# A change to a kernel

A Trainium2 kernel in raw Bass. Each change is traced through the code before it is run; then its result is given, and at the end why.

## The inputs

From the reference program:

~~~python
D_MODEL = 1024
BATCH = 1
SEQ = 256
DEPTH = 2
HEAD_DIM = 64
A_Q_HEADS = 8
A_KV_HEADS = 2
A_BLOCK = 128
WINDOW = 128
ROPE_THETA = 10000.0
B_HEADS = 8
GRID_W = 64
NA_MAX_KH = 8
NA_KW = 16
NA_QBLOCK_W = 16
NA_SPAN_W = 2 * NA_KW
A_Q_DIM = A_Q_HEADS * HEAD_DIM
A_KV_DIM = A_KV_HEADS * HEAD_DIM
B_DIM = B_HEADS * HEAD_DIM
ATTN_IN = A_Q_DIM + 2 * A_KV_DIM + 3 * B_DIM
ATTN_OUT = A_Q_DIM + B_DIM
SSM_D_INNER = 2 * D_MODEL
SSM_HEAD_DIM = 64
SSM_HEADS = SSM_D_INNER // SSM_HEAD_DIM
SSM_GROUPS = 8
SSM_STATE = 128
SSM_CONV = 5
SSM_CHUNK = 128
SSM_CONV_DIM = SSM_D_INNER + 2 * SSM_GROUPS * SSM_STATE
SSM_IN = SSM_D_INNER + SSM_CONV_DIM + 2 * SSM_HEADS
D_FF = 4 * D_MODEL
DN_ALPHA = (2 * DEPTH) ** 0.25
DN_BETA = (8 * DEPTH) ** -0.25
LN_EPS = 1e-5
RMS_EPS = 1e-5
NEG_INF = -1e30
N_ATTN_LAYERS = (DEPTH + 1) // 2
N_SSM_LAYERS = DEPTH // 2
MIX_WIDTH = D_MODEL
CONV_CH = MIX_WIDTH // 2
CONV_GROUPS = 8
CONV_K = 31
DIFF_WIDTH = MIX_WIDTH - CONV_CH
D_FF_2 = 2816
def setup_inputs(seed=0):
    out = dict(first_inputs(seed))
    for name, value in second_inputs(seed + 1).items():
        if name != "x":
            out[name + "_2"] = value
    return out
def setup_inputs(seed=0):
    import zlib
    import numpy as np
    out = dict(_drawn_inputs(seed))
    spreads = {}
    factors = {'attn_sink': 8.0,
     'attn_rpb': 8.0,
     'ssm_conv_b': 4.026,
     'ssm_D': 4.839,
     'ffn1_norm_2': 4.919,
     'mix_norm_2': 2.914,
     'conv_norm_2': 20.475,
     'q_norm_2': 6.886,
     'k_norm_2': 7.37,
     'lambda_q2_2': 6.746,
     'lambda_k2_2': 3.6,
     'subln_norm_2': 18.095,
     'ffn2_norm_2': 6.152,
     'conv_b_2': 5.845,
     'lambda_q1_2': 5.435}
    for name, (base, spread) in spreads.items():
        noise = np.random.default_rng([zlib.crc32(name.encode()), seed]).standard_normal(out[name].shape)
        drawn = base * np.exp(spread * noise) if base else spread * noise
        out[name] = __import__('jax').numpy.asarray(drawn.astype(out[name].dtype))
    for name, factor in factors.items():
        out[name] = (out[name] * factor).astype(out[name].dtype)
    return out
~~~

## The kernel

This version passes the check below. Parts that the changes do not touch are left out, as marked.

~~~python
from contextlib import ExitStack
import math
import numpy as np
import concourse.bass as bass
from concourse import mybir
F32 = mybir.dt.float32
F32R = mybir.dt.float32r
ACT = mybir.ActivationFunctionType
ALU = mybir.AluOpType
AX = mybir.AxisListType
P = 128
T = 256
# ... lines 13 to 26 left out
DI = 2 * D
# ... lines 28 to 75 left out
LN_NAMES = ["ln1_0", "ln2_0", "ln1_1", "ffn1_0"]
LN_COUNT = {n: i + 1 for i, n in enumerate(LN_NAMES)}
# ... lines 78 to 86 left out
for _n, _w in (("ident", P), ("rot", P), ("dup0", P), ("rdup0", P), ("dup1", P), ("rdup1", P),
# ... lines 88 to 93 left out
def shape_constants():
# ... lines 95 to 100 left out
    put("ident", eye)
# ... lines 102 to 154 left out
def two_blocks(nc, A, out):
    with ExitStack() as ctx:
        def sb(name, shape, dt=F32):
            return ctx.enter_context(nc.sbuf_tensor(name, shape, dt))
        def sem(name):
            return ctx.enter_context(nc.semaphore(name))
# ... lines 161 to 174 left out
        ident = sb("ident", [P, P])
# ... lines 176 to 191 left out
        pg = ctx.enter_context(nc.psum_tensor("pg", [P, 4, 512], F32))
        class Carve:
            def __init__(self, at=0):
                self.at = at
            def __call__(self, *shape):
# ... lines 197 to 202 left out
                elif len(shape) == 3:
# ... lines 204 to 240 left out
        xs = cv(TT, DI)
# ... lines 242 to 310 left out
        def turn_out(name, b):
            if name in by_columns:
                return (pg[:, 2, :], pg[:, 3, :], acc[:, 0, :], acc[:, 2, :])[b]
            return pg[:, b % 4, :]
# ... lines 315 to 375 left out
        turned = sem("turned")
        gained = sem("gained")
# ... lines 378 to 389 left out
        rope_done = sem("rope_done")
        score_done = sem("score_done")
        score_taken = sem("score_taken")
        max_ready = sem("max_ready")
        exp_done = sem("exp_done")
        p_ready = sem("p_ready")
        pT_done = sem("pT_done")
        pt_ready = sem("pt_ready")
        pv_done = sem("pv_done")
        ot_hi = sem("ot_hi")
        ot_ready = sem("ot_ready")
        act_done = sem("act_done")
        h32_ready = sem("h32_ready")
        h_hi = sem("h_hi")
        h_sum = sem("h_sum")
        gate_lo = sem("gate_lo")
        gate_sum = sem("gate_sum")
        gate_taken = sem("gate_taken")
        rstd_ready = sem("rstd_ready")
        rstd_spread = sem("rstd_spread")
        rb_ready = sem("rb_ready")
        up_lo = sem("up_lo")
        h_ready = sem("h_ready")
        stored = sem("stored")
        dt_sum = sem("dt_sum")
        dt_soft = sem("dt_soft")
        dt_ready = sem("dt_ready")
        dt_ln = sem("dt_ln")
        g_ready = sem("g_ready")
        sums_ready = sem("sums_ready")
        decay_turned = sem("decay_turned")
        decay_ready = sem("decay_ready")
        sel_ready = sem("sel_ready")
        conv_done = sem("conv_done")
        conv_silu = sem("conv_silu")
        first_tile = sem("first_tile")
        xsT_done = sem("xsT_done")
        xs_ready = sem("xs_ready")
        z_ready = sem("z_ready")
        cb_done = sem("cb_done")
        skip_ready = sem("skip_ready")
        diff_done = sem("diff_done")
        e_ready = sem("e_ready")
        e_sum = sem("e_sum")
        m_ready = sem("m_ready")
        head_done = sem("head_done")
        y_gated = sem("y_gated")
        y_added = sem("y_added")
        y_stat = sem("y_stat")
        y_moved = sem("y_moved")
# ... lines 440 to 445 stand in the diff
        rel_sum = sem("rel_sum")
        rel_row = sem("rel_row")
        rel_out = sem("rel_out")
        gate_raw = sem("gate_raw")
        mix_rstd = sem("mix_rstd")
        mix_spread = sem("mix_spread")
        mix_rb = sem("mix_rb")
        gate_ready = sem("gate_ready")
        u_ready = sem("u_ready")
        qk_sq = sem("qk_sq")
        qk_sum = sem("qk_sum")
        qk_std = sem("qk_std")
        qk_rstd = sem("qk_rstd")
        qk_exp = sem("qk_exp")
        qk_spread = sem("qk_spread")
        qk_ready = sem("qk_ready")
        v_ready = sem("v_ready")
        sc2_done = sem("sc2_done")
        sc2_taken = sem("sc2_taken")
        mx2_ready = sem("mx2_ready")
        ex2_done = sem("ex2_done")
        mix_ready = sem("mix_ready")
        mixT_done = sem("mixT_done")
        mixT_ready = sem("mixT_ready")
        o2_done = sem("o2_done")
        osq_std = sem("osq_std")
        o2_norm = sem("o2_norm")
        oT_done = sem("oT_done")
        o2_hi = sem("o2_hi")
        o2_ready = sem("o2_ready")
        cconv = sem("cconv")
        diag_ready = sem("diag_ready")
        pe_conv = sem("pe_conv")
        csq = sem("csq")
        csum = sem("csum")
        cstd = sem("cstd")
        crstd = sem("crstd")
        cspread = sem("cspread")
        cnorm = sem("cnorm")
        c_hi = sem("c_hi")
        c_ready = sem("c_ready")
        def at(base, it, per):
            return base if it is None else base + it * per
        def head_pair(n):
            c = 2 * ((n - 4) // 2)
            return K2[:, c:c + 2, :].rearrange("p c t -> p (c t)")
        def padded_queries(n, m):
            c = 2 * ((n - 4) // 2)
            return Q2[m * HD:(m + 1) * HD, m, c:c + 2, :].rearrange("p c t -> p (c t)")
        class Link:
# ... lines 496 to 522 left out
        def _(sp):
# ... lines 524 to 568 left out
            for n, c in enumerate(SSM_COLS):
                if n == DT_AT:
                    load(U_SSM + n, v_ssm[:, :, c:c + 64], width=KC * 64)
                elif n > DT_AT:
# ... lines 573 to 592 left out
        def _(pool):
# ... lines 594 to 667 left out
            for g in range(SG):
                b = g % 2
                pool.wait_ge(xs_ready, g + 1)
                for h in range(g * GH, (g + 1) * GH):
                    pool.wait_ge(e_ready, 2 * h + 2)
                    e = E[:, h % 4, 0:4:3, :]
                    pool.tensor_tensor(e, e, E[:, h % 4, 4:6, :], ALU.add).then_inc(e_sum, 1)
                    t = h % GH
                    if t < TT:
                        if g >= 2 and t == 0:
                            pool.wait_ge(y_gated, g - 1)
                        xg = xs[:, t, g * U:g * U + U].rearrange("p (h e) -> p h e", h=GH)
                        ds = d_skip[:, g * GH:(g + 1) * GH]
                        pool.tensor_tensor(xD[b][:, t, :].rearrange("p (h e) -> p h e", h=GH), xg,
                                           ds.unsqueeze(2).broadcast_to([P, GH, HD]), ALU.mult).then_inc(skip_ready, 1)
            pool.wait_ge(norm_ready, NORM_AT["ln1_1"] + 2)
            pool.dma_start(rel[0:BUCKETS, :], A["rel_bias_2"]).then_inc(lam_in, 16)
            for i, n in enumerate(("lambda_q1_2", "lambda_q2_2")):
                pool.dma_start(lam_q[:, 2 * i:2 * i + 2, :], A[n].unsqueeze(0).broadcast_to([P, DEPTH, HD])) \
                    .then_inc(lam_in, 16)
            for i, n in enumerate(("lambda_k1_2", "lambda_k2_2")):
                pool.dma_start(lam_k[:, 2 * i:2 * i + 2, :], A[n].unsqueeze(0).broadcast_to([P, DEPTH, HD])) \
                    .then_inc(lam_in, 16)
            pool.wait_ge(h_ready, HG_MLP[1] + 3)
            settle(2, "ln1_1")
            rows_load(3)
            pool.wait_ge(rel_row, 1)
            pool.dma_start(rel_dram, rvec[0:DH, :]).then_inc(rel_out, 16)
            pool.wait_ge(rel_out, 16)
            for h in range(DH):
                for off, k0, n in ((128, 0, 128), (0, 128, 256)):
                    src = bass.AP(rel_dram.tensor, rel_dram.offset + h * 384 + off, [[1, P], [1, n]])
                    pool.dma_start(rbias[:, h, k0:k0 + n], src).then_inc(bias_in, 16)
            for h in range(DH):
                pool.wait_ge(bias_evac, h + 1)
                if h == 0:
                    pool.wait_ge(const_in, CONST_BLK)
                pool.tensor_tensor(rbias[:, h, :], rbias[:, h, :], blk_const("causal"), ALU.add) \
                    .then_inc(bias_ready, 1)
            for l in range(DEPTH):
                if l == 0:
                    split(U_FFN[0] + 1)
                for u in range(U_MIX[l] + 2, U_MIX_OUT[l] + OUT_UNITS):
                    split(u)
        @block.scalar
        def _(act):
            link = Link(act, act_link)
            def split(u, it=None, per=0):
                if u >= N_UNITS:
                    return
                act.wait_ge(raw_ready[u % RING], at(16 * (u // RING + 1), it, 16 * per // RING))
                if u >= RING:
                    act.wait_ge(unit_done, at(u - RING + 1, it, per))
                act.copy(w_hi[:, u % RING, :], w_raw[:, u % RING, :]).then_inc(hi_ready, 1)
            def turn(name, gain, bias):
                turn_banks(name, gain, bias, 0, TURN_CHUNKS[TURNS.index(name)] // 2)
            def turn_banks(name, gain, bias, b0, b1):
                for b in range(b0, b1):
                    k = TURN_BANK[name] + b
                    act.wait_ge(turned, k + 1)
                    if bias is not None and b >= 2:
                        act.wait_ge(xt_ready, k - 1)
                    for c in range(2):
                        j = 2 * b + c
                        ins = act.activation(op_hi[:, j, :] if bias is None else turn_buf[:, b % 2, c, :],
                                             turn_out(name, b)[:, c * T:(c + 1) * T], ACT.Identity,
                                             scale=1.0 if gain is None else pcol[:, gain + j:gain + j + 1],
# ... lines 735 to 740 stand in the diff
                for t in range(TT):
                    act.wait_ge(var_ready, 2 * (k - 1) + t + 1)
                    act.activation(std[:, t:t + 1], mv[:, t, 1:2], ACT.Sqrt, bias=lnb[:, 0:1]) \
                        .then_inc(std_ready, 1)
                    if t == 0:
                        link(act.activation(part[:, 0:1], mv[:, 0, 0:1], ACT.Identity, scale=-1.0))
                        act.wait_ge(norm_ready, NORM_AT[LN_NAMES[k - 1]] + 1)
                        link(act.activation(part[:, 1:2], part[:, 0:1], ACT.Identity, scale=rstd[:, 0:1]))
                        for a in range(2):
                            cols = slice(a * 512, a * 512 + 512)
                            act.activation(xn[:, 0, cols], X[:, 0, cols], ACT.Identity, scale=rstd[:, 0:1],
                                           bias=part[:, 1:2]).then_inc(norm_first, 1)
            def turn_columns(name, gain, base):
                def square(q):
                    t, a = quarters(True)[q]
                    act.wait_ge(x_new, base + q + 1)
                    link(act.activation(scrap[q], X[:, t, a * 512:(a + 1) * 512].rearrange("p (a n) -> p a n", a=2),
                                        ACT.Square, accum_out=ssum[:, q:q + 1]))
                    if a == 0:
                        link(act.activation(part[:, t:t + 1], ssum[:, q:q + 1], ACT.Identity, scale=1.0 / D,
                                            bias=lnb[:, 1:2]))
                    else:
                        act.activation(std[:, t:t + 1], ssum[:, q:q + 1], ACT.Sqrt, bias=part[:, t:t + 1],
                                       scale=1.0 / D).then_inc(std_ready, 1)
                square(0)
                turn_banks(name, gain, None, 0, 2)
                square(1)
                square(2)
                turn_banks(name, gain, None, 2, 4)
                square(3)
            def rms_tile(t, src_ready, base):
                for a in range(2):
                    q = 2 * t + a
                    act.wait_ge(src_ready, base + q + 1)
                    link(act.activation(scrap[q], X[:, t, a * 512:(a + 1) * 512].rearrange("p (a n) -> p a n", a=2),
                                        ACT.Square, accum_out=ssum[:, q:q + 1]))
                    if a == 0:
                        link(act.activation(part[:, t:t + 1], ssum[:, q:q + 1], ACT.Identity, scale=1.0 / D,
                                            bias=lnb[:, 1:2]))
                act.activation(std[:, t:t + 1], ssum[:, q:q + 1], ACT.Sqrt, bias=part[:, t:t + 1],
                               scale=1.0 / D).then_inc(std_ready, 1)
            def hidden(h, u_in, it=None, per_h=0, per_u=0, b=0):
                act.wait_ge(unit_done, at(u_in + 1, it, per_u))
                act.copy(act_pair, low_half(b)).then_inc(act_done, 1)
            def gate_low(u_in, it=None, per_u=0, b=0):
                act.wait_ge(unit_done, at(u_in + 1, it, per_u))
                act.copy(act_pair, low_half(b)).then_inc(gate_lo, 1)
            def gate_silu(h, it=None, per_h=0):
                act.wait_ge(gate_sum, at(h - HG_FFN[0] + 1, it, per_h))
                act.activation(act_buf[:, :], act_buf[:, :], ACT.Silu).then_inc(act_done, 1)
# ... lines 791 to 873 left out
            act.dma_start(ident[:, :], A["consts"][:, 0:P]).then_inc(ident_in, 16)
# ... lines 875 to 907 left out
            for n in range(A_UNITS):
# ... lines 909 to 918 left out
                elif n == 1:
                    act.copy(q_raw[:, 1, 0:T], bank[:, 0:T])
                    act.copy(q_raw[:, 1, T:2 * T], acc[:, 2, 0:T]).then_inc(attn_evac, 1)
                elif n == 2:
                    act.copy(k_raw, bank[:, 0:T])
                    act.copy(va, bank[:, T:2 * T].rearrange("p (t n) -> p t n", t=TT)).then_inc(attn_evac, 1)
                elif n < 5:
                    act.copy(QT[:, 4 + 2 * (n - 3):6 + 2 * (n - 3), :].rearrange("p c (r x) -> p c r x", x=GRID_W),
                             mirrored(bank, 2)).then_inc(attn_evac, 1)
                elif n < 7:
                    act.copy(KT[:, 2 + 2 * (n - 5):4 + 2 * (n - 5), :], pair).then_inc(attn_evac, 1)
                elif n == 8:
# ... lines 931 to 972 left out
            act.copy(ident_r[:, :], ident[:, :]).then_inc(sel_ready, 1)
# ... lines 974 to 1029 left out
            def squares(g):
                act.wait_ge(y_gated, g + 1)
                for t in range(TT):
                    ins = act.activation(scrap[3].rearrange("p a n -> p (a n)")[:, t * U:(t + 1) * U],
                                         xs[:, t, g * U:g * U + U], ACT.Square, accum_out=ysq[:, t, g:g + 1])
# ... lines 1035 to 1058 left out
            for l in range(DEPTH):
# ... lines 1060 to 1069 left out
                def diag_taps(j):
                    for k in range(DIAGS[j], DIAGS[j + 1]):
                        wc = COL["conv_w"] + l * P + 4 * k + 3
                        ins = act.activation(diag_tap(k), ident[:, :], ACT.Identity, scale=pcol[:, wc:wc + 1])
# ... lines 1074 to 1152 left out
                for t in range(TT):
                    ins = act.activation(cdev[:, t:t + 1], square_sum(t), ACT.Sqrt, bias=lnb[:, 1:2], scale=1.0 / CCH)
                ins.then_inc(cstd, 1)
                link(act.activation(part[:, 0:1], lnb[:, 0:1], ACT.Silu))
                for i, (a, z) in enumerate(((0, 1), (1, 2), (2, 4))):
                    act.wait_ge(cnorm, 3 * l + i + 1)
                    for c in range(a, z):
                        k = COL["conv_norm"] + 4 * l + c
                        ins = act.activation(c32[:, c, :], osq[c // 2][:, c % 2, :], ACT.Silu, scale=pcol[:, k:k + 1])
                    link(ins)
                    act.copy(op_hi[:, 8 + a:8 + z, :], c32[:, a:z, :]).then_inc(c_hi, 1)
                    if i == 0:
                        act.wait_ge(unit_done, u + 10)
                        act.activation(V2[:, 1, :], acc[:, 1, :], ACT.Identity, scale=rstd[:, 1:2]) \
                            .then_inc(v_ready, 1)
                exp_step(4)
                exp_step(5)
                split(o + 2)
                exp_step(6)
                exp_step(7)
                link(act.activation(part[:, 0:1], lnb[:, 0:1], ACT.Sqrt))
                turned_mix(2)
                o2_square(l, 0)
                o2_root(l, 0)
                turned_mix(3)
                o2_high(l, 0)
                split(o + 3)
                o2_square(l, 1)
                o2_root(l, 1)
                o2_high(l, 1)
                for n in range(2, OUT_UNITS):
                    split(U_MIX_OUT[l] + n + 2)
                turn_columns(f"ffn2_{l}", COL["ffn2"] + 8 * l, 4 * (5 + 3 * l))
                swiglu(U_FFN[2 * l + 1], HG_FFN[2 * l + 1])
        @block.vector
        def _(dve):
            link = Link(dve, dve_link)
            def split(u, it=None, per=0):
                if u >= N_UNITS or it is None and by_pool(u):
                    return
                dve.wait_ge(hi_ready, at(u + 1, it, per))
                if it is None and by_pool(u - 1):
                    dve.wait_ge(lo_ready, u)
                s = u % RING
                dve.tensor_tensor(w_lo[:, s, :], w_raw[:, s, :], w_hi[:, s, :].bitcast(F32), ALU.subtract) \
                    .then_inc(lo_ready, 1)
            def turn(name, gain=None, u_next=None):
                turn_banks(name, gain, 0, TURN_CHUNKS[TURNS.index(name)] // 2)
                if u_next is not None:
                    split(u_next)
# ... lines 1203 to 1209 stand in the diff
                    if name in LN_COUNT and b == 0:
                        for c in range(2):
                            if c == 0:
                                dve.wait_ge(half_gained, LN_COUNT[name])
                            else:
                                dve.wait_ge(gained, k + 1)
                            link(dve.tensor_copy(op_hi[:, c, :], turn_buf[:, 0, c, :]))
                            ins = dve.tensor_tensor(op_lo[:, c, :], turn_buf[:, 0, c, :], op_hi[:, c, :].bitcast(F32),
                                                    ALU.subtract)
                            if c == 0:
                                ins.then_inc(half_ready, 1)
                    elif name in LN_COUNT:
                        link(dve.tensor_copy(hi, turn_buf[:, b % 2, :, :]))
                        ins = dve.tensor_tensor(op_lo[:, dst, :], turn_buf[:, b % 2, :, :], hi.bitcast(F32),
# ... lines 1224 to 1229 stand in the diff
                                                           in1=op_hi[:, c, :].bitcast(F32),
                                                           op0=ALU.mult, op1=ALU.subtract)
                            if c == 0:
                                ins.then_inc(y_half, 1)
                    elif gain is None:
                        ins = dve.tensor_tensor(op_lo[:, dst, :], turn_out(name, b).rearrange("p (c t) -> p c t", c=2),
                                                hi.bitcast(F32), ALU.subtract)
                    else:
                        for c in range(2):
                            j = 2 * b + c
                            ins = dve.scalar_tensor_tensor(out=op_lo[:, j, :],
                                                           in0=turn_out(name, b)[:, c * T:(c + 1) * T],
                                                           scalar=pcol[:, gain + j:gain + j + 1],
                                                           in1=op_hi[:, j, :].bitcast(F32),
                                                           op0=ALU.mult, op1=ALU.subtract)
                    ins.then_inc(xt_ready, 1)
            def bank_done(u_last, k, q):
                if q < 3:
                    dve.wait_ge(sum_done, 3 * (k - 1) + q + 1)
                else:
                    dve.wait_ge(unit_done, u_last + 1)
            def rstd_make(k, t):
                dve.wait_ge(std_ready, 2 * (k - 1) + t + 1)
                link(dve.reciprocal(rstd[:, t:t + 1], std[:, t:t + 1]))
            def ln(u_last, k, apply):
                if k > 1:
                    dve.wait_ge(x_settled, 2 * (k - 1))
                for q in range(4):
                    t, a = q // 2, q % 2
                    bank_done(u_last, k, q)
                    x = X[:, t, a * 512:(a + 1) * 512]
                    dve.scalar_tensor_tensor(out=x, in0=x, scalar=ALPHA, in1=acc[:, q, :], op0=ALU.mult,
                                             op1=ALU.add).then_inc(x_new, 1)
                    if q == 2:
                        dve.wait_ge(std_ready, 2 * (k - 1) + 1)
                        dve.reciprocal(rstd[:, 0:1], std[:, 0:1]).then_inc(norm_ready, 1)
                    dve.wait_ge(x_new, 4 * (k - 1) + q + 1)
                    ins = dve.bn_stats(stats[:, t, a, :], x)
                    if a == 1:
                        link(ins)
                        dve.bn_aggr(mv[:, t, :], stats[:, t, :, :].rearrange("p a n -> p (a n)")) \
                            .then_inc(var_ready, 1)
                apply(k, 1)
            def normalise(k, t):
                rstd_make(k, t)
                parts = KC // 2
                w = D // parts
                for i in range(parts):
                    dve.tensor_scalar(xn[:, t, i * w:(i + 1) * w], X[:, t, i * w:(i + 1) * w], mv[:, t, 0:1],
                                      rstd[:, t:t + 1], ALU.subtract, ALU.mult).then_inc(norm_ready, 1)
            def settle(k, t):
                if t == 0:
# ... lines 1282 to 1384 left out
            def xs_evac(dve, j):
                dve.wait_ge(xsT_done, j + 1)
                dve.tensor_copy(xs[:, :, j * U:j * U + U], acc[:, 2 + j % 2, :].rearrange("p (t n) -> p t n", t=TT)) \
# ... lines 1388 to 1563 left out
            def y_add(g):
                dve.wait_ge(head_done, GH * (g + 1))
                dve.wait_ge(skip_ready, TT * (g + 1))
                dve.tensor_tensor(xs[:, :, g * U:g * U + U], acc[:, g % 2, :].rearrange("p (t n) -> p t n", t=TT),
                                  xD[g % 2], ALU.add).then_inc(y_added, 1)
            def y_gate(g):
                dve.wait_ge(y_added, g + 1)
                dve.wait_ge(z_ready, Z_UNITS // 2)
                yg = xs[:, :, g * U:g * U + U]
                dve.tensor_tensor(yg, yg, silz[:, :, g * U:g * U + U], ALU.mult).then_inc(y_gated, 1)
            def y_stats(g, t):
                dve.wait_ge(y_gated, g + 1)
                dve.bn_stats(ystat[:, t, g, :], xs[:, t, g * U:g * U + U]).then_inc(y_stat, 1)
# ... lines 1577 to 1606 left out
            def group_norm(g0, g1):
                for g in range(g0, g1):
                    for t in range(TT):
                        ins = dve.tensor_scalar(xs[:, t, g * U:g * U + U], xs[:, t, g * U:g * U + U],
# ... lines 1611 to 1830 left out
        def _(pe):
# ... lines 1832 to 1861 left out
            def project_fresh(u, fresh):
                take(u)
                for k0, k1 in LN_STEPS:
                    for c in range(2):
                        for k in range(k0, k1):
                            if c == 0 and k == 0:
                                pe.wait_ge(gained, TURN_BANK[fresh] + 1)
                                pe.wait_ge(half_ready, LN_COUNT[fresh])
                            elif c == 0 and (k == 1 or k % 2 == 0):
# ... lines 1871 to 1893 left out
            def project_pair(u, b, it=None, per=0, fresh=None, between=None, halves=False):
                take(u, it, per)
                if fresh in LN_COUNT:
# ... lines 1897 to 1899 left out
                for c, k0, k1 in order:
# ... lines 1901 to 1903 left out
                    for k in range(k0, k1):
                        if fresh in LN_COUNT and c == 0 and k == 0:
                            pe.wait_ge(gained, TURN_BANK[fresh] + 1)
                            pe.wait_ge(half_ready, LN_COUNT[fresh])
                        elif fresh and c == 0 and (k % 2 == 0 or fresh in LN_COUNT and k == 1):
# ... lines 1909 to 1929 left out
                        for t in range(TT):
                            for h in range(2):
                                ins = add(k, t, h)
                else:
                    for q, (t, h) in enumerate(quarters(columns is not None)):
                        for k in range(2):
                            if q == 2 and k == 1 and columns is not None:
                                turn_half(columns, 0)
                            ins = add(k, t, h)
                        if q < 3:
                            ins.then_inc(sum_done, 1)
                ins.then_inc(unit_done, 1)
            def output_part(u, chunk, i, first, last):
                k, t, h = i // 4, i // 2 % 2, i % 2
                ts = slice(t * P, t * P + P)
                o = k * D + h * 512
                return three(acc[:, 2 * t + h, :], wslice(u, o, o + 512),
                             (op_hi[:, chunk + k, ts], op_lo[:, chunk + k, ts]), first and k == 0, last and k == 1,
                             swap=True)
            def turn_chunk(src, j, t):
                o = pg[:, j // 2 % 4, (j % 2) * T + t * P:(j % 2) * T + t * P + P]
                return pe.transpose(o, src[:, t, j * P:(j + 1) * P], ident[:, :])
            def sums_before(name):
                l = int(name[-1])
                return 4 * (3 * l + {"ffn1": 3, "mix": 4, "ffn2": 5}[name[:-2]])
            def turn_half(name, a):
                for b in (2 * a, 2 * a + 1):
                    for t in range(TT):
                        pe.wait_ge(x_new, sums_before(name) + 2 * a + t + 1)
                        for j in (2 * b, 2 * b + 1):
                            o = (j % 2) * T + t * P
                            ins = pe.transpose(turn_out(name, b)[:, o:o + P], X[:, t, j * P:(j + 1) * P], ident[:, :])
                    ins.then_inc(turned, 1)
            def turn(name, src):
                n = TURNS.index(name)
                ready = NORM_AT[name]
                for t in range(TT):
                    for j in range(KC):
                        if name in LN_COUNT and t == 0 and j % 4 == 0:
                            pe.wait_ge(norm_first, 2 * LN_COUNT[name] - 1 + j // 4)
                        if NORM_PARTS[n] > 2 and t == 1 and j % 2 == 0:
                            pe.wait_ge(norm_ready, ready + 2 + j // 2)
                        ins = turn_chunk(src, j, t)
                        if t == 1 and j % 2 == 1:
                            ins.then_inc(turned, 1)
                    if name in LN_COUNT and t == 0:
                        warm(acc[:, 0, :], 3)
            def turn_group(g):
                pe.wait_ge(norm_ready, NORM_AT["y"] + g + 1)
                if g >= 4:
                    pe.wait_ge(xt_ready, TURN_BANK["y"] + g - 3)
                for c in range(2):
                    for t in range(TT):
                        ins = turn_chunk(xs, 2 * g + c, t)
                ins.then_inc(turned, 1)
            def mlp(u0, h0, fresh, between=None, late=None):
                project_pair(u0, FRESH, fresh=fresh)
                if between:
                    between()
                def groups(u1, h1, it=None, first=False, last=False):
                    for j in range(3):
                        if j or last:
                            pe.wait_ge(h32_ready, at(h1 + j, it, 3))
                        project_pair(u1 + 2 * j, 2 if j == 0 and not last else 0, it, 6)
                        pe.wait_ge(h_ready, at(h1 + j, it, 3))
                        if first and between and j == 0:
                            pe.wait_ge(rel_row, 1)
                        output(u1 + 1 + 2 * j, 8, first and j == 0, False, it, 6)
                groups(u0 + 1, h0 + 1, first=True)
                with pe.Fori(0, (G1 - 1) // 3 - 2) as it:
                    groups(u0 + 7, h0 + 4, it)
                if late:
                    late(0)
                groups(u0 + 2 * G1 - 7, h0 + G1 - 3, last=True)
                if late:
                    late(2)
                pe.wait_ge(h_ready, h0 + G1)
                output(u0 + 2 * G1 - 1, 10, False, True)
            def swiglu(u0, h0, fresh, columns=None):
                project_pair(u0, FRESH if fresh in LN_COUNT else 0, fresh=fresh, halves=True,
                             between=(lambda: turn_half(fresh, 1)) if fresh in by_columns else None)
                def spread_rstd():
                    pe.wait_ge(rstd_ready, (h0 - HG_FFN[0]) // G2 + 1)
                    for t in range(TT):
                        ins = pe.matmul(acc[:, 1, t * P:(t + 1) * P], rstd[:, t:t + 1].broadcast_to([P, P]),
                                        ident[:, :], start=True, stop=True)
                    ins.then_inc(rstd_spread, 1)
                late = fresh in LN_COUNT
                project_pair(u0 + 1, 2, between=None if late else spread_rstd)
                def group(u, h, it=None, first=False):
                    if not (first and late):
                        pe.wait_ge(gate_taken, at(h - HG_FFN[0], it, 1))
                    project_pair(u, 0, it, 3, between=spread_rstd if first and late else None)
                    pe.wait_ge(h_sum, at(h, it, 1))
                    project_pair(u + 1, 2, it, 3)
                    pe.wait_ge(h_ready, at(h, it, 1))
                    output(u + 2, 8, first, False, it, 3)
                group(u0 + 2, h0 + 1, first=True)
                with pe.Fori(0, G2 - 3) as it:
                    group(u0 + 5, h0 + 2, it)
                group(u0 + 3 * G2 - 4, h0 + G2 - 1)
                pe.wait_ge(h_ready, h0 + G2)
                output(u0 + 3 * G2 - 1, 10, False, True, columns=columns)
            def warm(bank, n):
                for _ in range(n):
                    pe.matmul(bank, zeros[:, 0:1].broadcast_to([P, P]), zeros[:, 0:1].broadcast_to([P, 512]),
                              start=True, stop=True)
# ... lines 2037 to 2047 left out
            def key_spread(j):
# ... lines 2049 to 2051 left out
                for c in range(2):
                    for t in range(TT):
                        k = (c * TT + t) * 2
                        ins = pe.matmul(spread_bank(j)[:, c * T + t * P:c * T + t * P + P],
                                        hexp[:, j % 2, k * HD:(k + 2) * HD], ident[:, :], start=True, stop=True)
# ... lines 2057 to 2070 left out
            def turn_x(a):
                for t in range(TT):
                    pe.wait_ge(x_in[2 * a + t], 16)
                    for j in range(4 * a, 4 * a + 4):
                        ins = turn_chunk(X, j, t)
                        if t == 1 and j % 2 == 1:
                            ins.then_inc(turned, 1)
# ... lines 2078 to 2099 left out
            def prob_turn(h):
# ... lines 2101 to 2104 left out
                for kt in range(TT):
                    for qt in range(TT):
                        ins = pe.transpose(pg[:, 0, kt * T + qt * P:kt * T + qt * P + P],
                                           prob[:, h % 4, qt, kt * P:kt * P + P], ident[:, :])
                ins.then_inc(pT_done, 1)
            def prob_turn_pair(h):
# ... lines 2111 to 2113 left out
                for g in (h, h + 1):
                    for kt in range(TT):
                        for qt in range(TT):
                            for r in range(2):
                                last = g > h and kt == TT - 1 and qt == TT - 1
                                rows, o = slice(r * HD, r * HD + HD), (g % 2) * T + (kt * TT + qt) * HD
                                ins = pe.transpose(acc[:, 1 + r, o:o + HD],
                                                   prob[rows, g % 4, qt, kt * P:kt * P + P], ident[rows, rows])
# ... lines 2122 to 2137 left out
            def par_turn(b0, b1):
                for b in range(b0, b1):
                    r = ROW_BLOCKS[b]
                    pe.transpose(par_block(b)[:, 0:r], prow[0:r, b, :], ident[0:r, 0:r]).then_inc(par_turned, 1)
            for n in range(A_UNITS):
# ... lines 2143 to 2156 left out
                elif n >= 7:
                    project_wide(u, n - 7, (1, 0), first_tile if n == 8 else None, attn_evac if n == 7 else None, 7,
                                 beside)
                elif n < 2:
# ... lines 2161 to 2261 left out
            for n in range(len(SSM_COLS)):
                u = U_SSM + n
                bank = pg[:, n % 4, :]
                if n >= 4:
                    if n < CONV_UNITS:
                        pe.wait_ge(conv_done, n - 3)
                    elif n > DT_AT:
# ... lines 2269 to 2276 left out
                elif n > DT_AT:
                    project_wide(u, z % 2, (z // 2 % 2 * 2, z // 2 % 2 * 2 + 1))
                elif n == 0:
# ... lines 2280 to 2282 left out
                if n == DT_AT + 7:
                    pe.wait_ge(sums_ready, 1)
                    for t in range(TT):
                        ins = pe.transpose(acc[:, 1, t * 64:t * 64 + 64], dt_a[:, t * P:t * P + P], ident[0:64, 0:64])
                    ins.then_inc(decay_turned, 1)
                if XS_AT <= n < XS_AT + Z_UNITS:
# ... lines 2289 to 2292 left out
                    for t in range(TT):
                        for c in range(2):
                            ins = pe.transpose(acc[:, 2 + j % 2, t * U + c * P:t * U + c * P + P],
                                               xsT[:, j % 2, c, t * P:t * P + P], ident[:, :])
# ... lines 2297 to 2308 left out
                    if h >= 2:
                        pe.wait_ge(e_ready, 2 * (h - 2) + d + 1)
                    g = g_pair[:, :, :, :].rearrange("p t a n -> p (t a n)")[:, (1 - d) * P:(4 - d) * P]
                    pe.matmul(o, select[:, r:r + 1].broadcast_to([P, P]), g, start=True, stop=False)
                    o = o.rearrange("p (a n) -> p a n", n=P)[:, 0:3:2, :]
                    pe.matmul(o, ident_r[:, :], neg_tri[:, d:d + 1, :].broadcast_to([P, 2, P]), start=False,
                              stop=True).then_inc(diff_done, 1)
            def y(h):
                g = h // GH
                e0 = (h % GH) * HD
                pe.wait_ge(m_ready, h + 1)
                if h % GH == 0 and g >= 2:
                    pe.wait_ge(y_gated, g - 1)
                for lt, terms in enumerate((((0, 0), (2, 1)), ((1, 0), (3, 1)))):
                    for i_, (a, st) in enumerate(terms):
                        ins = pe.matmul(acc[:, g % 2, lt * U + e0:lt * U + e0 + HD], E[:, h % 4, a, :],
                                        xs[:, st, h * HD:(h + 1) * HD], start=i_ == 0, stop=i_ == 1)
                ins.then_inc(head_done, 1)
            pe.wait_ge(z_ready, Z_UNITS // 2 - 1)
            pe.wait_ge(xs_ready, 8)
            pe.wait_ge(g_ready, 1)
            pe.wait_ge(sel_ready, 1)
            cb(0)
            diff(0)
            pe.wait_ge(z_ready, Z_UNITS // 2)
            diff(1)
            for h in range(SH):
                if h == 0:
                    warm(acc[:, 3, :], 5)
                if h + 2 < SH:
                    if (h + 2) % GH == 0:
                        cb((h + 2) // GH)
                    diff(h + 2)
                if h == 0:
                    warm(acc[:, 3, :], 5)
                if h == SH - 1:
                    warm(pg[:, 0, :], 4)
                y(h)
            turn_group(0)
            pe.wait_ge(y_added, SG - 1)
            warm(acc[:, 0, :], 3)
            for n in range(DI // U - 1):
                u = U_SSM_OUT + n
                take(u)
                if n == 0:
                    pe.wait_ge(y_half, 1)
                else:
                    pe.wait_ge(xt_ready, TURN_BANK["y"] + n + 1)
                for i in range(8):
                    if n == 0 and i == 1:
                        pe.wait_ge(y_added, SG)
                    if n == 0 and i == 4:
                        pe.wait_ge(xt_ready, TURN_BANK["y"] + 1)
                    if n == 0 and i == 3:
                        turn_group(1)
                    if i == 4 and n + 2 < SG:
                        turn_group(n + 2)
                    ins = output_part(u, 2 * n, i, n == 0, False)
                ins.then_inc(unit_done, 1)
            pe.wait_ge(xt_ready, TURN_BANK["y"] + SG)
            output(U_SSM_OUT + SG - 1, 2 * (SG - 1), False, True)
            warm(pg[:, 3, :], 4)
            turn("ln1_1", xn)
            def distance_bias():
                pe.wait_ge(lam_in, 80)
                pe.wait_ge(const_in, CONST_BLK)
                pe.matmul(acc[0:DH, 0, 0:384], rel[0:BUCKETS, :], blk_const("buckets")[0:BUCKETS, :], start=True,
                          stop=True).then_inc(rel_sum, 1)
            def bias_strips(h0):
                pe.wait_ge(bias_in, 16 * (2 + DH * 2))
                if h0:
                    pe.wait_ge(bias_evac, h0)
                for h in (h0, h0 + 1):
                    pe.matmul(pg[:, 2 + h % 2, 0:384], blk_const("flip"), rbias[:, h, :], start=True, stop=True) \
                        .then_inc(bias_flipped, 1)
            mlp(U_MLP[1], HG_MLP[1], "ln1_1", distance_bias, bias_strips)
            for l in range(DEPTH):
                if l == 0:
                    pe.wait_ge(bias_evac, DH)
                    warm(pg[:, 3, :], 4)
                    turn("ffn1_0", xn)
                swiglu(U_FFN[2 * l], HG_FFN[2 * l], f"ffn1_{l}", f"mix_{l}")
                def score2(s):
                    h, m = s // 2, s % 2
                    if s < 2:
                        pe.wait_ge(qk_sq, 4 * l + 1 + s)
                    else:
                        pe.wait_ge(sc2_taken, 8 * l + s - 1)
                    if s % DH == 0:
                        pe.wait_ge(qk_ready, 2 * l + s // DH + 1)
                    pe.matmul(pg[:, s % 2, 0:P], Q2[:, m, h, 0:P], K2[:, h, 0:P], start=True, stop=True)
                    pe.matmul(pg[:, s % 2, P:384], Q2[:, m, h, P:T], K2[:, h, :], start=True, stop=True) \
                        .then_inc(sc2_done, 1)
                def mix_turn(h):
                    k = DH * l + h
                    pe.wait_ge(mix_ready, k + 1)
                    if h == 0:
                        pe.wait_ge(qk_std, 4 * l + 4)
                    if k >= 1:
                        pe.wait_ge(mixT_ready, k)
                    for o in (0, P, 2 * P):
                        ins = pe.transpose(pg[:, 2, o:o + P], pmix[:, k % 2, o:o + P], ident[:, :])
                    ins.then_inc(mixT_done, 1)
                def conv_taps(k0, k1):
                    for k in range(k0, k1):
                        if k == 0:
# ... lines 2415 to 2430 left out
                def conv_spread():
                    pe.wait_ge(crstd, l + 1)
                    for t in range(TT):
                        ins = pe.matmul(acc[:, 3, t * P:(t + 1) * P], cdev[:, t:t + 1].broadcast_to([P, P]),
                                        ident[:, :], start=True, stop=True)
                    ins.then_inc(cspread, 1)
                def o2_turn(a):
                    pe.wait_ge(o2_norm, 2 * l + a + 1)
                    for h in (2 * a, 2 * a + 1):
                        for t in range(TT):
                            o = (h % 2) * T + t * P
                            ins = pe.transpose(oT_bank(a)[:, o:o + P], O2[:, h, t * P:(t + 1) * P], ident[:, :])
# ... lines 2443 to 2455 left out
                def spread_tokens():
                    pe.wait_ge(mix_rstd, l + 1)
                    for t in range(TT):
                        ins = pe.matmul(acc[:, 3, t * P:(t + 1) * P], rstd[:, t:t + 1].broadcast_to([P, P]),
                                        ident[:, :], start=True, stop=True)
                    ins.then_inc(mix_spread, 1)
                first_gate(U_MIX[l])
                for n in range(1, 8):
# ... lines 2464 to 2466 left out
                    elif n in (5, 7):
# ... lines 2468 to 2567 left out
~~~

## The check

Each version is built for the chip and then run in the instruction-level simulator with its race detector on. The run must end, and the outputs must be finite and agree with the reference within bounds. A version can fail by a data race, a semaphore race, a deadlock, NaN or inf, wrong values, a read of memory that it has not written, or a refusal by the build. The simulator fills memory that was never written with NaN and refuses most reads of bytes that still belong to an earlier tile.

## Change 1, to the kernel above

~~~diff
--- before.py
+++ after.py
@@ -440,6 +440,7 @@
         y_sq = sem("y_sq")
         y_std = sem("y_std")
         y_half = sem("y_half")
+        y_high = sem("y_high")
         lam_in = sem("lam_in")
         lam_sum = sem("lam_sum")
         lam_exp = sem("lam_exp")
@@ -735,6 +736,8 @@
                                              bias=0.0 if bias is None else pcol[:, bias + j:bias + j + 1])
                         if name in LN_COUNT and j == 0:
                             ins.then_inc(half_gained, 1)
+                        if name == "y" and j == 0:
+                            ins.then_inc(y_high, 1)
                     ins.then_inc(gained, 1)
             def ln_std(k):
                 link(act.activation(part[:, 0:1], lnb[:, 0:1], ACT.Sqrt))
@@ -1203,7 +1206,9 @@
             def turn_banks(name, gain, b0, b1):
                 for b in range(b0, b1):
                     k = TURN_BANK[name] + b
-                    if name not in LN_COUNT or b:
+                    if name == "y" and b == 0:
+                        dve.wait_ge(y_high, 1)
+                    elif name not in LN_COUNT or b:
                         dve.wait_ge(gained, k + 1)
                     dst = slice(2 * b, 2 * b + 2)
                     hi = op_hi[:, dst, :]
@@ -1224,6 +1229,8 @@
                                                 ALU.subtract)
                     elif name == "y" and b == 0:
                         for c in range(2):
+                            if c == 1:
+                                dve.wait_ge(gained, k + 1)
                             ins = dve.scalar_tensor_tensor(out=op_lo[:, c, :],
                                                            in0=turn_out(name, b)[:, c * T:(c + 1) * T],
                                                            scalar=pcol[:, gain + c:gain + c + 1],
~~~

### Trace

1. The diff, hunk by hunk.
- Hunk 1: new semaphore `y_high`.
- Hunk 2 (ScalarE `turn_banks`): for `name == "y"`, `j == 0`, the activation that reads `turn_out("y", 0)[:, 0:T]` and writes `op_hi[:, 0, :]` increments `y_high`.
- Hunk 3 (VectorE `turn_banks`): for `"y"`, `b == 0`, the wait `gained >= k + 1` becomes `y_high >= 1`.
- Hunk 4 (VectorE): `dve.wait_ge(gained, k + 1)` now stands before the `c == 1` instruction; both instructions read `turn_out(name, b)[:, c * T:(c + 1) * T]` and `op_hi[:, c, :]` and write `op_lo[:, c, :]`.

2. Semaphore count. One name is added to a list of about a hundred printed names; the Trainium skill, "Trainium Kernel Development and Optimization", gives 256 per NeuronCore. The full count is left out, and one more is small growth.

3. Does any instruction carry two increments? With `j == 0`, `c == 0`: `ins.then_inc(y_high, 1)`. The loop goes on to `c == 1`, `ins` is rebound, and `ins.then_inc(gained, 1)` lands on the `j == 1` activation. `"y"` is not in `LN_NAMES`, so `half_gained` is not added. One increment each.

4. Can `y_high >= 1` be met by different increments? `j = 2 * b + c` is 0 only for `b = 0, c = 0`. For `b = 1`, `j` is 2, 3; for `b = 4`, 8, 9; for `b = 7`, 14, 15. So within one pass over the banks of `"y"` there is one increment, value 0 to 1, and one wait. The call sites on ScalarE and VectorE are left out. TensorE runs `turn_group(0)` once, outside any printed loop, which matches a single pass.

5. Deadlock? The `j == 0` activation waits on `act.wait_ge(turned, k + 1)`, incremented by the last transpose of `turn_group(0)`. The VectorE wait is now met by an earlier ScalarE instruction than before, and the old wait is kept one instruction later. No new cycle arises.

6. SBUF reads. VectorE `c = 0` reads `op_hi[:, 0, :]`, written by the activation carrying `y_high`; the increment is attached to the producer. VectorE `c = 1` reads `op_hi[:, 1, :]`, behind `gained >= k + 1`, attached to its producer. TensorE reads `op_hi[:, 0]` and `op_lo[:, 0]` at `n = 0, i = 0` (`k = 0`) after `y_half >= 1`, which follows `y_high` through VectorE. At `i = 4` (`k = 1`) it waits `xt_ready >= TURN_BANK["y"] + 1`, incremented by the `c = 1` instruction. These are all ordered.

7. Which PSUM bytes does `"y"`, `b = 0` use? `turn_group(0)` calls `turn_chunk(xs, 2 * g + c, t)`, which writes `pg[:, j // 2 % 4, (j % 2) * T + t * P: ...]`. For `j = 0`: bank index 0, columns 0–255; for `j = 1`: bank index 0, columns 256–511. `pg` is `[P, 4, 512]` fp32, so `pg[:, 0, :]` is 512 × 4 = 2048 bytes per partition, exactly one bank. `turn_out("y", 0)` must be `pg[:, 0, :]` for the passing code to read what was written there. Both halves lie in one bank, on all 128 partitions.

8. Is the TensorE write ordered before the VectorE read? All four transposes precede `turned`; ScalarE waits on it, then `y_high` follows. Closed by that chain.

9. Are ScalarE and VectorE kept apart on that bank? Before the change VectorE waited for `gained >= k + 1`, that is, for the ScalarE read of columns 256–511, before touching `pg[:, 0, :]`. Now:
- ScalarE `c = 0` reads columns 0–255, increments `y_high`.
- ScalarE `c = 1` reads columns 256–511; no wait stands between it and `c = 0` (`bias is None` or `b < 2` skips the `xt_ready` wait).
- VectorE `c = 0`, released by `y_high`, reads `in0 = turn_out(name, b)[:, 0:T]`, columns 0–255 of the same bank.
ScalarE `c = 1` waits on nothing from VectorE, and VectorE `c = 0` waits on nothing from ScalarE `c = 1`. The Trainium skill, "PSUM — Partial Sum Buffer", states that two engines on one bank and quadrant at once raise a collision error, a ScalarE read against a VectorE read included, also at disjoint columns, and that colliding readers get wrong data. Both start right after the same activation completes, so they overlap. This is an unordered pair on one bank.

10. Does the LN path excuse this? There VectorE, after `half_gained`, reads `turn_buf[:, 0, c, :]` and `op_hi`, not `turn_out`; it never touches the bank while ScalarE `c = 1` reads it. The `"y"` branch differs in taking `in0` from PSUM.

11. Later banks `b = 1 … 7` keep `dve.wait_ge(gained, k + 1)` through the `elif`, unchanged.

12. Weighing. Counts, SBUF order and waits hold. The one fault is the VectorE read of `pg[:, 0, 0:256]` unordered against the ScalarE read of `pg[:, 0, 256:512]`, missing on every schedule. A pass would need the detector to ignore read-against-read on a bank. The forecast is a PSUM bank conflict, reported as a data race.

Verdict before the run: it fails with a data race (chance of passing: 17 in 100).

### Result

The version failed with a data race.

~~~text
PsumBankConflict: PSUM bank conflict (core 0): DVE READ(pg) and the earlier Activation READ(pg) both use PSUM bank 4, partitions 0-31, and nothing orders them: the earlier instruction is Activation instruction #408 and engine DVE is only synchronized with Activation instructions through #407.
Prior Instruction I-1566 : ACT Activation out=[dt.float32r@op_set+512:[[8192, 128], [1, 256]]] in=[dt.float32@pg_set+256:[[2048, 128], [1, 256]], 0, dt.float32@pcol_set+113:[[640, 128], [1, 1]], 0] func=ActivationFunctionType.Identity  update:S[gained]++1
Current Instruction I-3752 : DVE TensorScalarPtr wait:S[y_high]>=1 out=[dt.float32r@op_set+256:[[8192, 128], [1, 256]]] in=[dt.float32@pg_set:[[2048, 128], [1, 256]], dt.float32@pcol_set+112:[[640, 128], [1, 1]], dt.float32@op_set:[[8192, 128], [1, 256]]] op0=AluOpType.mult reverse0=False op1=AluOpType.subtract reverse1=False apply_transpose=False is_tensor_scalar_addr=False is_scalar_tensor_tensor=True is_tensor_tensor_scan=False negate_second_output=False  update:S[y_half]++1
~~~

## Trying a fix

Step 9 already found this fault. The earlier Activation READ, #408 with `S[gained]++1`, is ScalarE's `j == 1` read at `pg_set+256`; the DVE READ waiting on `S[y_high]>=1` starts at `pg_set`. Both use bank 4, and DVE knows Activation only through #407. A repair can separate the halves by bank, or order the two reads. A ScalarE wait on `y_half` could close a cycle through left-out lines, so the second half moves to `acc[:, 3, :]`, with TensorE's overwrite of it at `i == 3` held for `xt_ready`.

~~~diff
--- before.py
+++ after.py
@@ -309,4 +309,8 @@
         token_rstd = xn[:, 0, 512:512 + T]
         by_columns = [f"{s}_{l}" for l in range(DEPTH) for s in ("ffn1", "mix", "ffn2")][1:]
+        def turn_side(name, b, c):
+            if name == "y" and b == 0 and c == 1:
+                return acc[:, 3, T:2 * T]
+            return turn_out(name, b)[:, c * T:(c + 1) * T]
         def turn_out(name, b):
             if name in by_columns:
@@ -732,5 +736,5 @@
                         j = 2 * b + c
                         ins = act.activation(op_hi[:, j, :] if bias is None else turn_buf[:, b % 2, c, :],
-                                             turn_out(name, b)[:, c * T:(c + 1) * T], ACT.Identity,
+                                             turn_side(name, b, c), ACT.Identity,
                                              scale=1.0 if gain is None else pcol[:, gain + j:gain + j + 1],
                                              bias=0.0 if bias is None else pcol[:, bias + j:bias + j + 1])
@@ -1233,5 +1237,5 @@
                                 dve.wait_ge(gained, k + 1)
                             ins = dve.scalar_tensor_tensor(out=op_lo[:, c, :],
-                                                           in0=turn_out(name, b)[:, c * T:(c + 1) * T],
+                                                           in0=turn_side(name, b, c),
                                                            scalar=pcol[:, gain + c:gain + c + 1],
                                                            in1=op_hi[:, c, :].bitcast(F32),
@@ -1988,5 +1992,7 @@
                 for c in range(2):
                     for t in range(TT):
-                        ins = turn_chunk(xs, 2 * g + c, t)
+                        j = 2 * g + c
+                        ins = pe.transpose(turn_side("y", g, c)[:, t * P:(t + 1) * P],
+                                           xs[:, t, j * P:(j + 1) * P], ident[:, :])
                 ins.then_inc(turned, 1)
             def mlp(u0, h0, fresh, between=None, late=None):
@@ -2365,8 +2371,7 @@
                     if n == 0 and i == 1:
                         pe.wait_ge(y_added, SG)
-                    if n == 0 and i == 4:
-                        pe.wait_ge(xt_ready, TURN_BANK["y"] + 1)
                     if n == 0 and i == 3:
                         turn_group(1)
+                        pe.wait_ge(xt_ready, TURN_BANK["y"] + 1)
                     if i == 4 and n + 2 < SG:
                         turn_group(n + 2)
~~~

After `y_high`, VectorE reads `pg[:, 0, 0:T]` while ScalarE reads `acc[:, 3, T:2 * T]`, so the banks differ. The `xt_ready` wait before `i == 3` covers both readers before TensorE overwrites that bank, and adds no cycle. The new risk is a left-out reader of `acc[:, 3, :]` near the last head; `m_ready` has likely ordered any such reader, since `turn_group(0)` follows `y(SH - 1)`. That makes a pass likely. Chance of passing: 84 in 100.

The patched version passed the check.

The run confirms that the halves may sit in two banks and reports no unordered reader of `acc[:, 3, :]`; the patched version was not run on a chip. The patch cures the fault and keeps the early `y_high` start. It gives up one overlap: part `i == 3` can no longer run before the `xt_ready` wait, which stood at `i == 4`. The freedom of `acc[:, 3, :]` and the cycle feared from a `y_half` wait were guesses at left-out lines; the cycle stays untested.

## Why change 1 failed

The rule comes from the Trainium skill, "PSUM — Partial Sum Buffer": two engines that access one bank and quadrant at the same time collide, read against read and at disjoint columns included. In the passing kernel `dve.wait_ge(gained, k + 1)` stood before both VectorE reads, so ScalarE had finished with the bank; the change left only `y_high` before the first of them. On a chip an overlap raises the collision error and can give wrong reads (not run).

The trace in hindsight. Step 9 decided it: it named the pair in the message, with step 7 placing both halves in one bank. Step 4 rested on left-out call sites, step 2 on an unprinted semaphore count, and step 7 inferred `turn_out("y", 0)` since the kernel as printed leaves out `by_columns`; the context line of the patch shows that `"y"` is not in it, and the operands `pg_set` and `pg_set+256` confirm the inference. Step 9 goes too far in "so they overlap": the printed lines show that nothing orders the two reads, so they may overlap, and that is all the message reports. The result settles step 12's doubt: the detector reports read against read on one bank. The patched version bears out steps 3 to 6: with the banks apart, the early `y_high` release passed.

To carry over. When a wait is weakened so that one engine may start on part of a PSUM tile while another engine is still on a different part, compute the bank and the 32-partition quadrants of each part. If they share a bank and a quadrant, the two accesses need an order between them, even at disjoint columns and even if both are reads.
